# A change to a kernel

A Trainium2 kernel in Tile. Each change is traced through the code before it is run; then its result is given, and at the end why.

## The inputs

From the reference program:

~~~python
D_MODEL = 1024
BATCH = 1
SEQ = 512
DEPTH = 2
D_MIX = D_MODEL
W_CONV = D_MIX // 4
W_GLA = D_MIX // 4
W_MLA = D_MIX // 4
W_CFM = D_MIX // 4
SC_WIDTH = 3
GLA_HEADS = 4
GLA_DV = W_GLA // GLA_HEADS
GLA_DK = GLA_DV // 2
GLA_LOWRANK = 16
GLA_TAU = 16.0
GLA_CHUNK = 64
MLA_HEADS = 4
MLA_V_DIM = W_MLA // MLA_HEADS
MLA_NOPE = 64
MLA_ROPE = 32
MLA_Q_RANK = 256
MLA_KV_RANK = 128
ROPE_BASE = 10000.0
Q_BLOCK = 128
CFM_WIDTH = 31
D_FF = 2816
FFN_CONV_WIDTH = 3
DN_ALPHA = (2.0 * DEPTH) ** 0.25
DN_BETA = (8.0 * DEPTH) ** -0.25
EPS = 1e-5
SPLIT_SIZES = (
    W_CONV, W_CONV, W_CONV,
    GLA_HEADS * GLA_DK, GLA_HEADS * GLA_DK, W_GLA, W_GLA,
    GLA_LOWRANK, GLA_LOWRANK,
    MLA_Q_RANK, MLA_KV_RANK, MLA_ROPE,
    2 * W_CFM,
)
D_IN = sum(SPLIT_SIZES)
CHUNK = 64
N_MEM = 256
ROPE_THETA = 10000.0
LN_EPS = 1e-5
POOL_GROUPS = 4
POOL_GROUP_DIM = 128
POOL_WINDOWS = (2, 4, 8, 16)
POOL_WIDTH = POOL_GROUPS * POOL_GROUP_DIM
ATT_HEADS = 8
ATT_HEAD_DIM = 64
def setup_inputs(seed=0):
    out = dict(first_inputs(seed))
    for name, value in second_inputs(seed + 1).items():
        if name != "x":
            out[name + "_2"] = value
    return out
def setup_inputs(seed=0):
    import zlib
    import numpy as np
    out = dict(_drawn_inputs(seed))
    spreads = {}
    factors = {'b_gla_a': 5.862,
     'g_gla_head': 10.802,
     'g_mla_q': 5.06,
     'g_cfm_ln': 16.157,
     'b_cfm_ln': 11.242,
     'b_in_2': 6.198,
     'pool_scale_2': 8.989}
    for name, (base, spread) in spreads.items():
        noise = np.random.default_rng([zlib.crc32(name.encode()), seed]).standard_normal(out[name].shape)
        drawn = base * np.exp(spread * noise) if base else spread * noise
        out[name] = __import__('jax').numpy.asarray(drawn.astype(out[name].dtype))
    for name, factor in factors.items():
        out[name] = (out[name] * factor).astype(out[name].dtype)
    return out
~~~

## The kernel

This version passes the check below. Parts that the changes do not touch are left out, as marked.

~~~python
import itertools
import math
from contextlib import ExitStack, contextmanager
import numpy as np
import concourse.bass as bass
import concourse.tile as tile
from concourse import mybir
from concourse.bass import ds
F32 = mybir.dt.float32
FR = mybir.dt.float32r
I32 = mybir.dt.int32
U8 = mybir.dt.uint8
AF = mybir.ActivationFunctionType
OP = mybir.AluOpType
AX = mybir.AxisListType
PSUM = bass.MemoryType.PSUM
DRAM = bass.MemoryType.DRAM
S = 512
D = 1024
NT = 4
EPS = 1e-5
ALPHA = math.sqrt(2.0)
FF = 2816
FT = 22
FFN_PARTS = (6, 4, 4, 4, 4)
# ... lines 26 to 32 stand in the diff
    out = np.zeros((128, k, len(cols)), w.dtype)
    on = cols >= 0
    out[:, :, on] = w.reshape(k, 128, -1)[:, :, cols[on]].transpose(1, 0, 2)
    return out.reshape(128, -1)
def tok_units(w, c, kp):
    blk = w[kp * 256:(kp + 1) * 256, c * 512:(c + 1) * 512]
    return blk.reshape(2, 128, 512).transpose(1, 0, 2).reshape(128, 1024)
def stack(units):
    return np.stack(units)
def cols(v):
    return v.reshape(-1, 128).T
def rng(a, n):
    return list(range(a, a + n))
def layout(i):
    A = {}
    f = lambda n: np.asarray(i[n])
    A["x"] = f("x").reshape(S, D)
# ... lines 50 to 57 left out
    for l in range(2):
        w = f("w_in")[l]
        o = {}
        at = 0
# ... lines 62 to 102 left out
        for c in range(2):
            v.append(f("w_sc_conv")[l][:, 128 * c:128 * c + 128].T)
        v += [cols(f("g_mla_q")[l]), cols(f("g_mla_kv")[l])]
        for c in range(2):
            v.append(f("w_cfm_dw")[l][:, 128 * c:128 * c + 128].T)
        v += [cols(f("g_cfm_ln")[l]), cols(f("b_cfm_ln")[l]), cols(f("g_branch")[l])]
        v.append(f("w_ffn_dw")[l].reshape(3, 44, 128).transpose(2, 1, 0).reshape(128, 132))
# ... lines 110 to 113 left out
    A["mem"] = np.ascontiguousarray(f("mem_2")[0].T.reshape(8, 128, 256).transpose(1, 0, 2).reshape(128, 2048))
    for l in range(2):
# ... lines 116 to 118 left out
        at = 0
# ... lines 120 to 127 left out
        for a in ([o["iq"] + 128 * j for j in range(4)] + [o["mq"] + 128 * j for j in range(4)]
                  + [o["u"] + 128 * j for j in range(4)]):
            units.append(fm(a))
            bias.append(b[a:a + 128])
        units += [tok_units(wv, 0, kp) for kp in range(4)]
        for j in range(4):
            for n in ("q", "k"):
                units.append(fm(o[n] + 128 * j))
                bias.append(b[o[n] + 128 * j:][:128])
        units.append(np.zeros_like(units[0]))
        A[f"xwin{l}"] = stack(units)
        units = []
        for n in (2, 0, 1):
            for j in range(8):
                a = o["g"] + 1024 * n + 128 * j
                units.append(fm(a))
                bias.append(b[a:a + 128])
# ... lines 145 to 152 left out
        for n in (2, 0, 1):
            wb = f("w_br_2")[l][n]
            units += [np.concatenate([fm_unit(wb, rng(128 * m, 128)), fm_unit(wb, rng(128 * m + 128, 128))], 1)
# ... lines 156 to 168 left out
def shape_constants():
# ... lines 170 to 173 left out
    for lv in (0, 1, 2, 4, 8, 16, 32, 64):
        if lv == 0:
            m.append(p[:, None] == p[None, :])
        else:
            m.append((p[:, None] // (2 * lv) == p[None, :] // (2 * lv)) & (p[:, None] // lv != p[None, :] // lv))
    c["gmask"] = np.concatenate(m[1:], 1).astype(np.float32)
    c["tri"] = (p[:, None] < p[None, :]).astype(np.float32)
# ... lines 181 to 196 left out
    c["iota"] = np.broadcast_to(p.astype(np.float32), (128, 128))
    cnt = np.zeros((1, 64), np.float32)
    for g in range(4):
        cnt[0, 16 * g:16 * g + 16] = 1.0 / np.minimum(np.arange(16) + 1, 2 << g)
    c["rcnt"] = np.broadcast_to(cnt, (128, 64))
    return c
def merge(*chains):
    live = [[g, float(total), 0.0] for g, total in chains]
# ... lines 205 to 221 left out
class Lane:
    def __init__(self, net, name, ps=0, w=0, v=0):
        self.net, self.name, self.np, self.nw, self.nv = net, name, ps, w, v
        self.pp, self.ps = net.pp, net.ps
    def tile(self, shape, dt, tag, bufs):
        net = self.net
        return self.pp.tile(list(shape), dt, tag=self.name + tag, bufs=bufs, name=net.nm(self.name + tag))
    def P(self, shape=(128, 512), bufs=None):
        net = self.net
        return self.ps.tile(list(shape), F32, tag=self.name + "P", bufs=bufs or self.np, name=net.nm(self.name + "P"))
    def w(self, shape=(128, 512), dt=F32):
        return self.tile(shape, dt, "w", self.nw)
    def v(self, shape=(128, 256), dt=F32):
        return self.tile(shape, dt, "v", self.nv)
    def s(self, shape, dt=F32):
        n = int(np.prod(shape[1:]))
        return self.tile(shape, dt, *(("s16", 12) if n <= 16 else ("s64", 4)))
    def d(self):
        return self.tile((128, 128), F32, "d", 2)
class Net:
    def __init__(self, tc, A, out, ctx, dump=None):
        self.tc, self.nc, self.A, self.out, self.ctx = tc, tc.nc, A, out, ctx
        self.dump = (lambda n, a: dump(self, n, a)) if dump else (lambda *a: None)
        P = lambda name, bufs, **k: ctx.enter_context(tc.tile_pool(name=name, bufs=bufs, **k))
# ... lines 246 to 254 left out
        self.ones = self.cst.tile([128, 128], F32, name="ones")
# ... lines 256 to 260 left out
    def part(self, name):
        outer = getattr(self, "pp", None)
        with self.tc.tile_pool(name=name, bufs=1, reuse_waits="tile") as self.pp:
            yield
        self.pp = outer
    @contextmanager
    def phase(self, name):
        with self.part(name), self.tc.tile_pool(name=name + "_ps", bufs=1, space=PSUM, reuse_waits="tile") as self.ps:
            yield
    def const(self, name, w, pool=None):
        t = (pool or self.cst).tile([128, w], F32, name="c_" + name)
        self.nc.sync.dma_start(t, self.A[name])
        return t
    def nm(self, s):
        self.n += 1
        return f"{s}_{self.n}"
    def g8(self, dt=F32, shape=(128, 4, 512)):
        return self.g8p.tile(list(shape), dt, tag="g8", name=self.nm("g"))
# ... lines 279 to 286 left out
    def mm3(self, ps, a, b, start, stop):
        mm = self.nc.tensor.matmul
        mm(ps, a[0], b[0], start=start, stop=False)
        mm(ps, a[0], b[1], start=False, stop=False)
        mm(ps, a[1], b[0], start=False, stop=stop)
# ... lines 292 to 294 left out
    def rsqrt(self, L, v, n, scale=1.0, add=EPS):
        ve = self.nc.vector
# ... lines 297 to 302 left out
        ve.tensor_scalar(x, v, scale, add, op0=OP.mult, op1=OP.add)
        i = L.s([128, n], I32)
        ve.tensor_scalar(i, x.bitcast(I32), 1, None, op0=OP.logical_shift_right)
# ... lines 306 to 308 left out
        for _ in range(3):
# ... lines 310 to 327 left out
    def ln_norm(self, L, t, gb, spill=None):
# ... lines 329 to 336 left out
        nm = L.s([128, 1])
        nc.vector.scalar_tensor_tensor(nm, mv[:, 0:1], -1.0, r, op0=OP.mult, op1=OP.mult)
        for c in range(2):
            cs = slice(c * 512, c * 512 + 512)
            tmp = L.w()
# ... lines 342 to 374 left out
        ps = L.P()
# ... lines 376 to 379 left out
        ps = [l.P() for l in lanes]
# ... lines 381 to 410 left out
    def tokfinal(self, L, st, lhs, kt, first, done, turn=None):
# ... lines 412 to 430 left out
        ps = L.P((128, NT))
# ... lines 432 to 435 left out
        return self.rsqrt(L, ps, NT, scale=1.0 / n)
    def feat_rsqrt(self, L, sq, n):
        nc = self.nc
        r = self.feat_r(L, sq, n)
        R = L.P()
# ... lines 441 to 451 left out
        ve = nc.vector
# ... lines 453 to 472 left out
        ve.tensor_tensor(out=a, in0=a, in1=m, op=OP.add)
# ... lines 474 to 514 left out
    def mixers_(self, l, x):
        nc = self.nc
        ve, ac = nc.vector, nc.scalar
        A = Lane(self, "A", ps=2)
        G = Lane(self, "G", ps=2, w=5, v=11)
        M = Lane(self, "M", ps=2, w=7, v=5)
        C = Lane(self, "C", w=4)
        C.P = A.P
        LN = Lane(self, "N", w=2)
        LN.P = G.P
        V = self.pp.tile([128, 85], F32, tag="vec", bufs=1, name=self.nm("vec"))
# ... lines 526 to 528 left out
        ve.tensor_scalar(w_dw, w_dw, 0.5, None, op0=OP.mult)
        gh = self.row(G, f"gh{l}", 256)
        ve.tensor_scalar(gh, gh, 0.5, None, op0=OP.mult)
# ... lines 532 to 537 left out
        ps = fst[0]
# ... lines 539 to 541 left out
        tmp = M.w()
        ve.tensor_tensor(out=kr[64:96], in0=ps[64:96], in1=self.trig[64:96], op=OP.mult)
        ve.tensor_tensor(out=tmp[64:96], in0=ps[96:128], in1=self.trig[96:128], op=OP.mult)
        ve.tensor_tensor(out=kr[64:96], in0=kr[64:96], in1=tmp[64:96], op=OP.add)
# ... lines 546 to 552 left out
        ac.activation(e, e, AF.Exp, scale=-1.0)
        ac.activation(e, e, AF.Ln, bias=1.0)
        ve.scalar_tensor_tensor(e, z, 0.0, e, op0=OP.min, op1=OP.subtract)
        q, k = G.w(), G.w()
        ps = fst[1]
        ac.activation(q, ps, AF.Copy, scale=32 ** -0.5)
        ps = fst[2]
# ... lines 560 to 573 left out
        def pad():
            return self.pp.tile([128, S + 30], F32, tag="pad", bufs=3, name=self.nm("pad"))
        def projections():
            for c in range(2):
# ... lines 578 to 580 left out
                th = C.w()
# ... lines 582 to 611 left out
        rs, ys, gb, nx = {}, {}, [], []
# ... lines 613 to 615 left out
        def convolutions():
# ... lines 617 to 632 left out
            P = C.P()
# ... lines 634 to 640 left out
            R = self.feat_rsqrt(C, sq, 256)
            y = branch(3)
            for c in range(2):
                ve.scalar_tensor_tensor(u[c], u[c], g_cl[:, c:c + 1], R, op0=OP.mult, op1=OP.mult)
                ve.tensor_scalar(u[c], u[c], b_cl[:, c:c + 1], None, op0=OP.add)
                th = C.w()
# ... lines 647 to 723 left out
        self.nc.scalar.activation(hi, src, AF.Copy, scale=g)
        self.nc.vector.scalar_tensor_tensor(lo, src, g, hi.bitcast(F32), op0=OP.mult, op1=OP.subtract)
    def gla_scores(self, L, q, k, dec):
        nc = self.nc
        ve, ac, po = nc.vector, nc.scalar, nc.gpsimd
        T = 1.0 / 16.0
# ... lines 730 to 751 left out
        while m < S:
            if m < 128:
                Q, K = L.w(), L.w()
            else:
# ... lines 756 to 758 left out
                Q, K = qk[:, 2 * i], qk[:, 2 * i + 1]
# ... lines 760 to 768 left out
            else:
                K = k
            if m < 128:
                diag(Q, K, lv)
            else:
                far.append((m // 128, Q, K))
            if 2 * m < S:
                n = S // (2 * m)
                bc = lambda a: a.to_broadcast([128, n, m])
# ... lines 778 to 781 left out
                ac.copy(nf[:, :, 0], fp[:, :, 0])
                po.tensor_tensor(out=nb[:, :, 0], in0=bs[:, :, 0], in1=bc(btr), op=OP.add)
                ac.copy(nb[:, :, 1], bs[:, :, 1])
# ... lines 785 to 789 left out
                else:
                    po.tensor_tensor(out=ns[:, :, 0], in0=fs[:, :, 0], in1=bc(ftr), op=OP.add)
                    ac.copy(ns[:, :, 1], fs[:, :, 1])
                    po.tensor_tensor(out=np_[:, :, 1], in0=bp[:, :, 1], in1=bc(btl), op=OP.add)
                    ac.copy(np_[:, :, 0], bp[:, :, 0])
# ... lines 795 to 800 left out
    def gla_out(self, L, t, ATd, far, gv, gm):
        nc = self.nc
        ve, ac = nc.vector, nc.scalar
        ss = L.s([128, 4])
        ss_t = [t ^ 1] + ([2, 3] if t < 2 else [0, 1])
        at = self.g8(shape=(128, 4, 384))
        for h in range(4):
            r = slice(32 * h, 32 * h + 32)
            ps = L.P((128, 384))
            for i, s in enumerate(ss_t):
                _, Q, K = far[min(i, 1)]
                nc.tensor.matmul(ps[:, i * 128:(i + 1) * 128], K[r, s * 128:(s + 1) * 128],
                                 Q[r, t * 128:(t + 1) * 128], start=True, stop=True, tile_position=(32 * h, 0))
            ac.copy(at[:, h], ps)
            yield 0.7
        ps = L.P((128, 256))
# ... lines 817 to 827 left out
        ve.tensor_reduce(out=ss, in_=sq, op=OP.add, axis=AX.X)
        ve.tensor_tensor(out=gm[t], in0=ps, in1=gm[t], op=OP.mult)
        r = self.rsqrt(L, ss, 4, scale=1.0 / 64)
        o = gm[t].rearrange("p (a b) -> p a b", a=4)
        ve.tensor_tensor(out=o, in0=o, in1=r.unsqueeze(2).to_broadcast([128, 4, 64]), op=OP.mult)
    def softmax(self, L, src, mx, scale, P):
        nc = self.nc
        nm = L.s([128, 1])
        nc.vector.tensor_scalar(nm, mx, -scale, None, op0=OP.mult)
        sm = L.s([128, 1])
        nc.scalar.activation(P, src, AF.Exp, bias=nm, scale=scale, accum_out=sm)
        r = L.s([128, 1])
        nc.vector.reciprocal(r, sm)
        return r
    def mla(self, L, wm, cq, ckv, kr, g_q, g_kv, attended):
        nc = self.nc
        ve, ac = nc.vector, nc.scalar
        R = self.feat_rsqrt(L, [self.square(L, a) for a in cq], 256)
# ... lines 846 to 848 left out
        R = self.feat_rsqrt(L, [self.square(L, ckv)], 128)
        ve.scalar_tensor_tensor(ckv, ckv, g_kv, R, op0=OP.mult, op1=OP.mult)
        yield 1
        Q, K = self.g8(), self.g8()
        T = self.trig
        v = []
        for t in range(NT):
# ... lines 856 to 858 left out
            ac.copy(vt, ps)
            v.append(vt)
        yield 1
        def queries(h):
# ... lines 863 to 866 left out
            ac.copy(Q[0:64, h], ps[0:64])
            tmp = L.w()
            ve.tensor_tensor(out=Q[64:96, h], in0=ps[64:96], in1=T[64:96], op=OP.mult)
            ve.tensor_tensor(out=tmp[64:96], in0=ps[96:128], in1=T[96:128], op=OP.mult)
            ve.tensor_tensor(out=Q[64:96, h], in0=Q[64:96, h], in1=tmp[64:96], op=OP.add)
        def keys(h):
            ps = L.P()
            nc.tensor.matmul(ps, wm[:, 1, h * 64:h * 64 + 128], ckv, start=True, stop=True)
            for j in range(2):
                ac.copy(K[0:64, h + j], ps[64 * j:64 * j + 64])
# ... lines 877 to 884 left out
        def scores(i):
# ... lines 886 to 890 left out
            ve.reduce_max(out=mx, in_=ps, axis=AX.X)
            r = self.softmax(L, ps, mx, 96 ** -0.5, PP[i])
            ve.tensor_scalar(PP[i], PP[i], r, None, op0=OP.mult)
        def turn(i):
            pt = self.ps.tile([128, 4, 128], F32, tag="T", bufs=1, name=self.nm("T"))
# ... lines 896 to 898 left out
            ac.copy(PT[i], pt)
        def attend(i):
            t, h = divmod(i, 4)
            if h == 0:
                O[t] = self.ps.tile([128, 2, 128], F32, tag="O", bufs=1, name=self.nm("O"))
# ... lines 904 to 909 left out
        for _ in pipeline(16, scores, turn, attend):
# ... lines 911 to 914 left out
    def ffn_(self, l, x):
        nc = self.nc
        ve, ac = nc.vector, nc.scalar
        A = Lane(self, "A", ps=4, w=8)
        B = Lane(self, "B", ps=4, w=3)
        V = self.pp.tile([128, 132], F32, tag="vec", bufs=1, name=self.nm("vec"))
# ... lines 921 to 924 left out
        for part, n in enumerate(FFN_PARTS):
            hid = []
            for m in range(m0, m0 + n):
                cv = []
                for half in range(2):
                    if m == 0 and half == 0:
                        first = self.fm_first([A] * 4, [up.next() for _ in range(4)], x, B)
# ... lines 932 to 934 left out
                    ac.activation(acc, ps, AF.Copy, scale=V[:, o + 1:o + 2])
# ... lines 936 to 939 left out
                    cv.append(acc)
                th = A.w()
                ac.activation(th, cv[0], AF.Tanh, scale=0.5)
                ve.scalar_tensor_tensor(th, th, 1.0, cv[0], op0=OP.add, op1=OP.mult)
                ve.tensor_tensor(out=th, in0=th, in1=cv[1], op=OP.mult)
                if len(hid) % 2 == 0:
                    pair = self.g8(FR)
                i = len(hid) % 2
                hid.append((pair[:, 2 * i], pair[:, 2 * i + 1]))
                self.split(hid[-1][0], hid[-1][1], th)
# ... lines 950 to 952 left out
            else:
                gb = self.ln_rows(2 + 2 * l)
                nx = self.new_x()
                self.hd = self.dram.tile([S, D], F32, name=self.nm("hd"))
                self.tokfinal(B, dn, lhs, n, False, lambda t: self.ln_norm(B, t, gb, self.hd),
                              lambda t: self.to_feat(B, t, nx))
                for t in (2, 3):
                    self.leave(t, nx)
            m0 += n
        return nx
    def block2_consts(self):
        nc = self.nc
# ... lines 965 to 971 stand in the diff
            nc.sync.dma_start(wr, self.A["wr"])
            self.wr = [self.blk.tile([128, 8, 16], FR, name=f"wr{i}") for i in range(2)]
            self.split(self.wr[0], self.wr[1], wr.rearrange("p (k e) -> p k e", k=8))
# ... lines 975 to 980 stand in the diff
            self.cos2 = self.blk.tile([128, S], F32, name="cos2")
            self.sin2 = self.blk.tile([128, S], F32, name="sin2")
            self.angles(L, "pos2", 3, 4, None, self.cos2)
            self.angles(L, "pos2", 3, None, 5, self.sin2)
            self.xd = self.dram.tile([S, D], F32, name="xd")
            self.yd = self.dram.tile([2 * S, D], F32, name="yd")
    def rotary(self, L, ps, bias, out):
        nc = self.nc
        a = L.w()
        nc.scalar.activation(a, ps, AF.Identity, bias=bias)
# ... lines 991 to 999 left out
    def mixing_(self, l, x):
        nc = self.nc
        ve, ac = nc.vector, nc.scalar
        A = Lane(self, "A", ps=2)
        B = Lane(self, "B", ps=1, w=6)
        I = Lane(self, "I", ps=3, w=4)
        I.Ps = I.P
        V = self.pp.tile([128, 49], F32, tag="vec", bufs=1, name=self.nm("vec"))
        nc.sync.dma_start(V, self.A[f"xvec{l}"])
        bias = lambda i: V[:, i:i + 1]
        hb = self.pp.tile([128, 24], F32, tag="hb", bufs=1, name=self.nm("hb"))
        ve.tensor_scalar(hb, V[:, 21:45], 0.5, None, op0=OP.mult)
        kept = lambda tag, n=512: self.pp.tile([128, n], F32, tag=tag, bufs=1, name=self.nm(tag))
# ... lines 1013 to 1017 left out
        raw = self.g8(shape=(128, 8, 256))
        nc.sync.dma_start(raw, self.A["mem"])
        mem = [self.g8(FR, (128, 8, 256)) for _ in range(2)]
# ... lines 1021 to 1024 left out
        ps = self.fm(A, st.next(), x)
        ik = B.w()
        ac.activation(ik, ps, AF.Identity, bias=bias(0))
# ... lines 1028 to 1030 left out
        iw = self.pp.tile([128, NT, 8], F32, tag="iw", bufs=1, name=self.nm("iw"))
        ac.activation(iw, tp[:, :, 64:72], AF.Copy, scale=8 ** -0.5)
        ik2 = kept("ik")
        self.rotary(B, ps, bias(0), ik2)
        ac.copy(ik2[64:128], ik2[0:64])
# ... lines 1036 to 1039 left out
        bm = (self.g8(FR), self.g8(FR))
        bp = (self.g8(FR), self.g8(FR))
        v = self.g8()
        queries = {}
        def projections():
            for h in range(4):
                mq = H.w()
# ... lines 1047 to 1053 left out
        with self.part(f"xmem{l}"):
            H = Lane(self, "H", w=4, v=6)
            H.P = I.P
            merge((self.index(I, iq, ik2, iw, mb), 8), (projections(), 12),
                  (self.memory(H, kv, queries, bm), 18))
        acc = [self.g8(), self.g8()]
        bst, gst = self.stream(f"wbr{l}"), self.stream(f"xgate{l}")
        bd = [self.pp.tile([128, NT, S], FR, tag="bd%d" % i, bufs=1, name=self.nm("bd")) for i in range(2)]
        qk = {}
        def heads():
            for j in range(4):
                q, k = (self.pp.tile([128, S], F32, tag=n, bufs=2, name=self.nm(n)) for n in "qk")
# ... lines 1066 to 1070 left out
        def gates(n, br, out=None):
            for m in range(8):
                ps = self.fm(A, gst.next(), x)
                th = B.w()
                ac.activation(th, ps, AF.Tanh, bias=hb[:, 8 * n + m:8 * n + m + 1], scale=0.5)
# ... lines 1076 to 1083 left out
                if n == 0:
                    ve.scalar_tensor_tensor(a, th, 1.0, ps, op0=OP.add, op1=OP.mult)
                else:
                    ve.scalar_tensor_tensor(th, th, 1.0, ps, op0=OP.add, op1=OP.mult)
                    if out is None:
                        nc.gpsimd.tensor_tensor(out=a, in0=a, in1=th, op=OP.add)
                    else:
                        ve.tensor_tensor(out=th, in0=a, in1=th, op=OP.add)
                        hi, lo = self.xk(out, m)
                        ac.activation(hi, th, AF.Copy, scale=0.5)
                        ve.scalar_tensor_tensor(lo, th, 0.5, hi.bitcast(F32), op0=OP.mult, op1=OP.subtract)
# ... lines 1095 to 1103 left out
    def merged(self, l, m, logits):
        nc = self.nc
        A = Lane(self, "A", ps=2)
        N = Lane(self, "N", ps=2, w=4)
        R = Lane(self, "R", ps=1)
        self.reload()
        ost = self.stream(f"xwout{l}")
        gb = self.ln_rows(5 + 2 * l)
        lhs = lambda k0: (lambda k, t: self.xk(m, k0 + k, slice(t * 128, t * 128 + 128)))
        self.tokfinal(A, ost, lhs(0), 4, True, lambda t: None)
        x = self.new_x()
        lg = R.P((128, NT, NE))
        def turn(t):
            self.to_feat(N, t, x)
            for k in range(8):
                self.mm3(lg[:, t, :], self.xk(x, k, slice(t * 128, t * 128 + 128)),
                         (self.wr[0][:, k], self.wr[1][:, k]), k == 0, k == 7)
# ... lines 1121 to 1127 stand in the diff
        ve.memset(mb[0], 0.0)
        ve.memset(mb[0][0:64, 64:128], NEG)
        for t in range(1, NT):
            n = 128 * (t + 1)
            sc = mb[t]
            for h in range(8):
                r = slice(64 * (h % 2), 64 * (h % 2) + 64)
                ps = L.P((128, n))
                nc.tensor.matmul(ps, iq[r, h // 2, t * 128:(t + 1) * 128], ik2[r, :n], start=True, stop=True)
                rel = L.w()
                ac.activation(rel[:, :n], ps, AF.Relu, scale=0.125)
                if h == 0:
                    ve.tensor_scalar(sc, rel[:, :n], iw[:, t, 0:1], None, op0=OP.mult)
                else:
                    ve.scalar_tensor_tensor(sc, rel[:, :n], iw[:, t, h:h + 1], sc, op0=OP.mult, op1=OP.add)
                if h % 4 == 3:
                    yield 1
            ve.memset(sc[0:64, n - 64:n], -2e38)
            for i in range(16):
                m8 = L.s([128, 8])
                ve.max(m8, sc)
                ve.match_replace(sc, m8, sc, -3e38)
                if i % 8 == 7:
                    yield 1
            ve.tensor_scalar(sc, sc, -3e38, NEG, op0=OP.not_equal, op1=OP.mult)
    def memory_kv(self, L, l, mem):
        nc = self.nc
        ac = nc.scalar
# ... lines 1156 to 1158 left out
        for h in range(4):
# ... lines 1160 to 1164 left out
            ac.copy(mk[:, h], ps)
        vp = [L.P() for _ in range(2)]
# ... lines 1167 to 1174 left out
        for t in range(2):
            ac.copy(kv[:, 2 + t], vp[t])
        return kv
    def memory(self, L, kv, queries, br):
        nc = self.nc
        ve, ac = nc.vector, nc.scalar
        mk = kv[:, 0:2].rearrange("p a (b c) -> p (a b) c", b=2)
        PP, PT, O = {}, {}, {}
        def scores(i):
# ... lines 1184 to 1188 left out
            ve.reduce_max(out=mx, in_=ps, axis=AX.X)
            r = self.softmax(L, ps, mx, 128 ** -0.5, PP[i])
            ac.activation(PP[i], PP[i], AF.Copy, scale=r)
        def turn(i):
            pt = self.ps.tile([128, 2, 128], F32, tag="T", bufs=1, name=self.nm("T"))
# ... lines 1194 to 1196 left out
            ac.copy(PT[i], pt)
        def attend(i):
            h, t = divmod(i, NT)
            if t == 0:
                O[h] = self.ps.tile([128, S], F32, tag="O", bufs=1, name=self.nm("O"))
# ... lines 1202 to 1208 left out
        for i, _ in enumerate(pipeline(16, scores, turn, attend)):
# ... lines 1210 to 1212 left out
    def pool(self, L, g, ps, bias, V, pw, br):
        nc = self.nc
        ve, ac = nc.vector, nc.scalar
        win = 2 << g
        u = L.w()
        ac.activation(u, ps, AF.Identity, bias=bias)
# ... lines 1219 to 1226 left out
        ve.scalar_tensor_tensor(d, s, 1.0 / win, u, op0=OP.mult, op1=OP.subtract)
        e = L.s([128, 16])
        ve.tensor_tensor(out=e[:, :win], in0=s[:, :win], in1=self.rcnt[:, 16 * g:16 * g + win], op=OP.mult)
        ve.tensor_tensor(out=d[:, :win], in0=e[:, :win], in1=u[:, :win], op=OP.subtract)
        ps = L.P()
        nc.tensor.matmul(ps, pw[:, g * 128:(g + 1) * 128], d, start=True, stop=True)
        sc = V[:, 45 + g:46 + g]
        ac.activation(br[0][:, g], ps, AF.Copy, scale=sc)
        ve.scalar_tensor_tensor(br[1][:, g], ps, sc, br[0][:, g].bitcast(F32), op0=OP.mult, op1=OP.subtract)
    def attention(self, L, qk, v, mb, br):
        nc = self.nc
        ve, ac = nc.vector, nc.scalar
        PP, PT, O = {}, {}, {}
        def scores(i):
# ... lines 1241 to 1246 left out
            sm = L.w()[:, :n]
            mx = L.s([128, 1])
            ve.tensor_tensor_reduce(sm, ps, mb[t], op0=OP.add, op1=OP.max, scale=1.0, scalar=-3e38, accum_out=mx)
            rr = self.softmax(L, sm, mx, 0.125, sm)
            ve.tensor_scalar(sm, sm, rr, None, op0=OP.mult)
            PP[i] = sm
        def turn(i):
            t = i % 4
            pt = self.ps.tile([128, t + 1, 128], F32, tag="T", bufs=1, name=self.nm("T"))
            for s in range(t + 1):
                nc.tensor.transpose(pt[:, s, :], PP[i][:, s * 128:(s + 1) * 128], self.ident)
            PT[i] = self.pp.tile([128, 4, 128], F32, tag="PT", bufs=2, name=self.nm("PT"))
            ac.copy(PT[i][:, :t + 1], pt)
        def attend(i):
            j, hh, t = i // 8, i // 4 % 2, i % 4
            h = 2 * j + hh
            if i % 8 == 0:
                O[j] = self.ps.tile([128, S], F32, tag="O", bufs=1, name=self.nm("O"))
            for s in range(t + 1):
                nc.tensor.matmul(O[j][64 * hh:64 * hh + 64, t * 128:(t + 1) * 128], v[:, s, h * 64:(h + 1) * 64],
                                 PT[i][:, s, :], start=s == 0, stop=s == t, tile_position=(0, 64 * hh))
            if i % 8 == 7:
                self.split(br[0][:, j], br[1][:, j], O[j])
        while 0 not in qk:
            yield None
        for i, _ in enumerate(pipeline(32, scores, turn, attend)):
# ... lines 1273 to 1394 stand in the diff
        self.nc.gpsimd.indirect_dma_start(out=xg, out_offset=None, in_=self.xd,
                                          in_offset=bass.IndirectOffsetOnAxis(ap=idx[:, 1, e:e + 1], axis=0),
                                          bounds_check=S - 1, oob_is_err=False)
    def turn(self, L, xg):
        xt = L.tile((128, 2, 8, 128), FR, "xt", 1)
        for half in range(2):
            ps = L.P((128, 4, 128))
            for j in range(4):
                k = half * 4 + j
                self.nc.tensor.transpose(ps[:, j, :], xg[:, k * 128:(k + 1) * 128], self.ident)
            self.split(xt[:, 0, half * 4:half * 4 + 4], xt[:, 1, half * 4:half * 4 + 4], ps)
        return xt
    def up(self, L, st, xt):
        nc = self.nc
        ve, ac = nc.vector, nc.scalar
# ... lines 1410 to 1418 left out
        ac.activation(a, ph[0], AF.Tanh, scale=0.5)
        ve.scalar_tensor_tensor(a, a, 1.0, ph[0], op0=OP.add, op1=OP.mult)
        ve.tensor_tensor(out=a, in0=ph[1], in1=a, op=OP.mult)
        return a
    def down(self, L, st, a, idx, e):
        nc = self.nc
        ve, ac = nc.vector, nc.scalar
        ps = L.P((128, 4, 128))
        for k in range(4):
            nc.tensor.transpose(ps[:, k, :], a[:, k * 128:(k + 1) * 128], self.ident)
        hi, lo = L.tile((128, 4, 128), FR, "hi", 1), L.tile((128, 4, 128), FR, "lo", 1)
        ac.activation(hi, ps, AF.Copy, scale=0.5)
        ve.scalar_tensor_tensor(lo, ps, 0.5, hi.bitcast(F32), op0=OP.mult, op1=OP.subtract)
        y = L.tile((128, D), F32, "y", 1)
        for c in range(2):
            ps = L.P()
            for kp in range(2):
                u = st.next()
                for j in range(2):
                    k = 2 * kp + j
                    self.mm3(ps, (hi[:, k], lo[:, k]), tuple(a[:, j * 512:(j + 1) * 512] for a in u), k == 0, k == 3)
            ac.activation(y[:, c * 512:(c + 1) * 512], ps, AF.Copy, scale=idx[:, 2, e:e + 1].bitcast(F32))
        nc.gpsimd.indirect_dma_start(out=self.yd,
                                     out_offset=bass.IndirectOffsetOnAxis(ap=idx[:, 0, e:e + 1], axis=0),
                                     in_=y, in_offset=None, bounds_check=2 * S - 1, oob_is_err=False)
    def moe(self, l, lg, last):
# ... lines 1445 to 1451 stand in the diff
            if next(turns) in range(WIDE, WIDE + EXTRA):
                return self.g8(shape=(128, 2, D)), nc.sync
            return self.wide.tile([128, 2, D], F32, tag="wide", bufs=WIDE, name=self.nm("wide")), nc.sync
        us, ds_ = Stream(self, self.A[f"wmoeu{l}"], wide=wide), Stream(self, self.A[f"wmoed{l}"], wide=wide)
        xg = self.g8(shape=(128, 2, D))
        nc.gpsimd.memset(xg, 0.0)
        for e in range(2):
            self.gather(xg[:, e], idx, e)
        xt, a = self.turn(T, xg[:, 0]), None
        for e in range(NE):
            nxt = self.up(H, us, xt)
            if e + 1 < NE:
                xt = self.turn(T, xg[:, (e + 1) % 2])
            if e + 2 < NE:
                self.gather(xg[:, e % 2], idx, e + 2)
            if e > 0:
                self.down(Y, ds_, a, idx, e - 1)
            a = nxt
        self.down(Y, ds_, a, idx, NE - 1)
        self.overflow(L, (T, H, Y, wide), l, xg[:, 0], info)
        gb = self.ln_rows(6 + 2 * l)
        self.hd = self.dram.tile([S, D], F32, name=self.nm("hd"))
        x = None if last else self.new_x()
        for t in range(NT):
            yy = self.wide.tile([128, 2, D], F32, tag="wide", bufs=WIDE, name=self.nm("yy"))
# ... lines 1477 to 1481 left out
            self.ln_norm(H, t, gb, None if last else self.hd)
# ... lines 1483 to 1485 left out
    def overflow(self, L, lanes, l, xg, info):
        nc = self.nc
        ve = nc.vector
        E, g, r, xs, xe, ctr, n = info
        rv = nc.values_load(n[0:1, 0:1], min_val=0, max_val=7)
        with self.tc.For_i(0, rv, 1):
            a, sel = L.s([128, 16]), L.s([128, 16])
            ve.tensor_scalar(a, xs, ctr, None, op0=OP.is_le)
            ve.scalar_tensor_tensor(sel, xe, ctr, a, op0=OP.is_gt, op1=OP.mult)
            ei = L.s([128, 1])
            ve.tensor_tensor(out=a, in0=sel, in1=self.iota[:, 0:16], op=OP.mult)
            ve.reduce_sum(out=ei, in_=a, axis=AX.X)
            eint = L.s([128, 1], I32)
            ve.tensor_copy(eint, ei)
            base = L.s([128, 1])
            ve.scalar_tensor_tensor(a, xs, ctr, sel, op0=OP.subtract, op1=OP.mult)
            ve.reduce_sum(out=base, in_=a, axis=AX.X)
# ... lines 1503 to 1509 stand in the diff
                ve.tensor_scalar(rr, r[j], base, None, op0=OP.subtract)
                for t in range(NT):
                    X = L.s([128, 2])
                    ve.tensor_copy(X[:, 0:1], self.dp1[:, 4 * j + t:4 * j + t + 1])
                    ve.tensor_copy(X[:, 1:2], g[j][:, t:t + 1])
                    oh = L.d()
                    ve.tensor_scalar(oh, self.iota, rr[:, t:t + 1], on[:, t:t + 1], op0=OP.is_equal, op1=OP.mult)
                    nc.tensor.matmul(T, oh, X, start=(j, t) == (0, 0), stop=(j, t) == (1, NT - 1))
            idx = self.slots(L, T, 1)
            e = nc.sync.value_load(eint[0:1, 0:1], min_val=0, max_val=NE - 1)
            T, H, Y, wide = lanes
            self.gather(xg, idx, 0)
            a = self.up(H, Stream(self, self.A[f"wmoeu{l}"], e * 8, wide), self.turn(T, xg))
            self.down(Y, Stream(self, self.A[f"wmoed{l}"], e * 4, wide), a, idx, 0)
            ve.tensor_scalar(ctr, ctr, 1.0, None, op0=OP.add)
    def run(self, upto=99):
# ... lines 1526 to 1529 left out
        with self.part("block1"):
            self.blk = self.pp
# ... lines 1532 to 1540 left out
    def run2(self, x, upto):
        with self.part("block2"):
            self.blk = self.pp
            self.block2_consts()
            for l in range(2):
                m = self.mixing(l, x)
                with self.part(f"wide{l}"):
                    self.wide = self.pp
                    lg = self.pp.tile([128, NT, NE], F32, tag="lg", bufs=1, name=self.nm("lg"))
                    with self.phase(f"xout{l}"):
                        self.merged(l, m, lg)
                    if upto == 101 + 10 * l:
                        return self.finish()
                    with self.phase(f"moe{l}"):
                        x = self.moe(l, lg, l == 1)
# ... lines 1556 to 1561 left out
class Stream:
    def __init__(self, net, src, base=None, wide=None):
        self.net, self.src, self.base, self.wide, self.i = net, src, base, wide, 0
    def load(self, n):
        net, i = self.net, self.i
        queue = net.nc.sync
        if n == 1:
            raw = net.rawp.tile([128, 1, 1024], F32, tag="raw", name=net.nm("raw"))
        else:
            raw, queue = self.wide()
# ... lines 1572 to 1574 left out
    def next(self):
        net = self.net
        n = 2 if self.wide else 1
        if self.i % n == 0:
            self.raw = self.load(n)
        raw = self.raw[:, self.i % n]
        self.i += 1
        hi = net.ringp.tile([128, 1024], FR, tag="hi", name=net.nm("hi"))
        lo = net.ringp.tile([128, 1024], FR, tag="lo", name=net.nm("lo"))
        net.split(hi, lo, raw)
        return hi, lo
def body(tc, A, out, upto=99, dump=None):
    with ExitStack() as ctx:
        Net(tc, A, out, ctx, dump).run(upto)
def kernel(**inputs):
# ... lines 1590 to 1593 left out
    A = {n: nc.dram_tensor("in_" + n, a.shape, mybir.dt.from_np(a.dtype), kind="ExternalInput").ap()
         for n, a in arrays.items()}
    out = nc.dram_tensor("out_0", (S, D), F32, kind="ExternalOutput").ap()
# ... lines 1597 to 1599 left out
    return r.results[0]["out_0"].reshape(1, S, D)
~~~

## The check

Each version is built for the chip and then run in the instruction-level simulator with its race detector on. The run must end, and the outputs must be finite and agree with the reference within bounds. A version can fail by a data race, a semaphore race, a deadlock, NaN or inf, wrong values, a read of memory that it has not written, or a refusal by the build. The simulator fills memory that was never written with NaN and refuses most reads of bytes that still belong to an earlier tile. Tile gives a tile its slot at its first write; tiles of one tag take their slots in the order in which the code first writes them, while other ready work may be reordered; a deadlock over slots is found when the kernel is built. The race detector takes semaphore waits and drains, with what follows from them, as order. Queue order serves between TensorE's matmuls and transposes, except in the row-tile case below; on another engine it does not order a compute instruction's write after an earlier compute instruction's read, whatever the distance. It also counts as data races, when nothing orders them, two engines on one PSUM bank and 32-partition quadrant, reads included; two matmuls from different row tiles of one tiling mode into one bank and quadrant; and two Pool instructions in which different Q7 cores both read or both write the same 16 partitions, the cores being counted from each operand's start partition. A wait on an engine's compute instruction covers its earlier compute instructions. Most reads of SBUF or PSUM bytes last written under another tensor's name are refused, padding included.

## Change 1, to the kernel above

~~~diff
--- before.py
+++ after.py
@@ -26,7 +26,7 @@
 NE = 16
 NEG = -1.0e30
 WIDE = 4
-EXTRA = 6
+EXTRA = 8
 def fm_unit(w, cols):
     k = w.shape[0] // 128
     cols = np.asarray(cols)
@@ -965,7 +965,11 @@
         with self.phase("c2"):
             L = Lane(self, "L", w=8)
             self.perm = self.const("perm", 128, self.blk)
-            self.tri = self.const("tri", 128, self.blk)
+            tri = L.w((128, 128))
+            nc.sync.dma_start(tri, self.A["tri"])
+            self.tri, self.one_r = (self.blk.tile([128, 128], FR, name=n) for n in ("tri_r", "one_r"))
+            nc.vector.tensor_copy(self.tri, tri)
+            nc.vector.tensor_copy(self.one_r, self.ones)
             self.iota = self.const("iota", 128, self.blk)
             self.rcnt = self.const("rcnt", 64, self.blk)
             wr = L.w((128, 128))
@@ -975,6 +979,12 @@
             self.rb = self.blk.tile([128, 16], F32, name="rb")
             src = self.A["rbias"]
             nc.sync.dma_start(self.rb, bass.AP(tensor=src.tensor, offset=src.offset, ap=[[0, 128], [1, 16]]))
+            self.rank = self.blk.tile([128, 2, 4], F32, name="rank")
+            for j in range(2):
+                nc.vector.tensor_scalar(self.rank[:, j], self.iota[:, 0:4], float(j - 3), None, op0=OP.add)
+            self.ahead = [self.blk.tile([128, 16, 4 + i], F32, name=f"ahead{i}") for i in (1, 2, 3)]
+            for a in self.ahead:
+                nc.vector.memset(a, 0.0)
             self.dp1 = self.blk.tile([128, 8], F32, name="dp1")
             for j in range(8):
                 nc.vector.tensor_scalar(self.dp1[:, j:j + 1], self.rc[:, 6:7], float(128 * j + 1), None, op0=OP.add)
@@ -1121,7 +1131,7 @@
         self.tokfinal(A, ost, lhs(4), 4, False, lambda t: self.ln_norm(N, t, gb, self.xd), turn)
         for t in (2, 3):
             turn(t)
-        nc.scalar.copy(logits, lg)
+        nc.scalar.activation(logits, lg, AF.Tanh, scale=0.5)
     def index(self, L, iq, ik2, iw, mb):
         nc = self.nc
         ve, ac = nc.vector, nc.scalar
@@ -1273,122 +1283,122 @@
             yield 1
             while i + 1 < 32 and (i + 1) // 8 not in qk:
                 yield None
-    def route(self, L, l, lg):
-        nc = self.nc
+    def route(self, L, l, th):
+        nc = self.nc
+        ve = nc.vector
+        tt = lambda o, a, b, op: ve.tensor_tensor(out=o, in0=a, in1=b, op=op)
+        stt = ve.scalar_tensor_tensor
         kt = lambda shape: self.pp.tile([128] + shape, F32, tag="keep%d" % len(shape), bufs=5, name=self.nm("keep"))
-        ve, ac = nc.vector, nc.scalar
-        tt = lambda o, a, b, op: ve.tensor_tensor(out=o, in0=a, in1=b, op=op)
-        rt = lambda shape: L.tile([128] + shape, F32, "rt", 10)
-        s = rt([NT, 16])
-        ac.activation(s, lg, AF.Tanh, scale=0.5)
-        ve.tensor_scalar(s, s, 0.5, 0.5, op0=OP.mult, op1=OP.add)
-        bi = rt([NT, 16])
+        rt = lambda shape: L.tile([128] + shape, F32, "rt", 9)
+        s, bi = rt([NT, 16]), rt([NT, 16])
+        ve.tensor_scalar(s, th, 0.5, 0.5, op0=OP.mult, op1=OP.add)
         tt(bi, s, self.rb.unsqueeze(1).to_broadcast([128, NT, 16]), OP.add)
-        v4 = bi.rearrange("p t (g e) -> p (t g) e", e=4)
-        sm = [L.s([128, 16]) for _ in range(5)]
-        a, b, c, d = (v4[:, :, i] for i in range(4))
-        tt(sm[0], a, b, OP.max)
-        tt(sm[1], a, b, OP.min)
-        tt(sm[2], c, d, OP.max)
-        tt(sm[3], c, d, OP.min)
-        tt(sm[4], sm[0], sm[2], OP.max)
-        tt(sm[0], sm[0], sm[2], OP.min)
-        tt(sm[1], sm[1], sm[3], OP.max)
-        tt(sm[0], sm[0], sm[1], OP.max)
+        v = bi.rearrange("p t (g e) -> p (t g) e", e=4)
+        pair = bi.rearrange("p t (x a) -> p (t x) a", a=2)
+        hi, lo = rt([NT * 4, 2]), rt([NT * 4, 2])
+        m1, m2, m3 = (L.s([128, 16]) for _ in range(3))
+        flat = lambda a: a.rearrange("p x a -> p (x a)")
+        tt(flat(hi), pair[:, :, 0], pair[:, :, 1], OP.max)
+        tt(flat(lo), pair[:, :, 0], pair[:, :, 1], OP.min)
+        D = self.ahead
+        tt(m1, hi[:, :, 0], hi[:, :, 1], OP.max)
+        tt(m2, hi[:, :, 0], hi[:, :, 1], OP.min)
+        tt(m3, lo[:, :, 0], lo[:, :, 1], OP.max)
+        for i in (1, 2, 3):
+            tt(D[i - 1][:, :, i:4], v[:, :, 0:4 - i], v[:, :, i:4], OP.is_ge)
+        tt(m2, m2, m3, OP.max)
+        diff = [rt([NT * 4, 4]) for _ in range(3)]
+        for i in (1, 2):
+            tt(diff[i - 1], D[i - 1][:, :, 0:4], D[i - 1][:, :, i:4 + i], OP.subtract)
         gs = L.s([128, NT, 4])
-        tt(gs.rearrange("p t g -> p (t g)"), sm[4], sm[0], OP.add)
-        i4 = self.iota[:, 0:4].unsqueeze(1).to_broadcast([128, NT, 4])
-        def first_max(val):
-            m = L.s([128, NT])
-            ve.reduce_max(out=m, in_=val, axis=AX.X)
-            e = L.s([128, NT, 4])
-            tt(e, val, m.unsqueeze(2).to_broadcast([128, NT, 4]), OP.not_equal)
-            e2 = L.s([128, NT, 4])
-            ve.scalar_tensor_tensor(e2, e, 100.0, i4, op0=OP.mult, op1=OP.add)
-            m2 = L.s([128, NT])
-            ve.tensor_reduce(out=m2, in_=e2, op=OP.min, axis=AX.X)
-            o = L.s([128, NT, 4])
-            tt(o, i4, m2.unsqueeze(2).to_broadcast([128, NT, 4]), OP.is_equal)
-            return o
-        og = first_max(gs)
-        tmp = rt([NT, 4, 4])
-        ogb = og.unsqueeze(3).to_broadcast([128, NT, 4, 4])
-        tt(tmp, bi.rearrange("p t (g e) -> p t g e", e=4), ogb, OP.mult)
-        wb = L.s([128, NT, 4])
-        ve.tensor_reduce(out=wb, in_=tmp.rearrange("p t g e -> p t e g"), op=OP.add, axis=AX.X)
-        o1 = first_max(wb)
-        wb2 = L.s([128, NT, 4])
-        ve.scalar_tensor_tensor(wb2, o1, -1e30, wb, op0=OP.mult, op1=OP.add)
-        o2 = first_max(wb2)
-        E, sc = [], []
-        for o in (o1, o2):
-            e = kt([NT, 16])
-            tt(e.rearrange("p t (g e) -> p t g e", e=4), ogb, o.unsqueeze(2).to_broadcast([128, NT, 4, 4]), OP.mult)
-            t = rt([NT, 16])
-            tt(t, e, s, OP.mult)
-            v = L.s([128, NT])
-            ve.reduce_sum(out=v, in_=t, axis=AX.X)
-            E.append(e)
-            sc.append(v)
+        tt(gs.rearrange("p t g -> p (t g)"), m1, m2, OP.add)
+        tt(diff[2], D[2][:, :, 0:4], D[2][:, :, 3:7], OP.subtract)
+        m = L.s([128, NT])
+        ve.reduce_max(out=m, in_=gs, axis=AX.X)
+        tt(diff[0], diff[0], diff[1], OP.add)
+        e1 = L.s([128, NT, 4])
+        tt(e1, gs, m.unsqueeze(2).to_broadcast([128, NT, 4]), OP.not_equal)
+        tt(diff[0], diff[0], diff[2], OP.add)
+        i4 = self.iota[:, 0:4].unsqueeze(1)
+        e2 = L.s([128, NT, 4])
+        stt(e2, e1, 100.0, i4.to_broadcast([128, NT, 4]), op0=OP.mult, op1=OP.add)
+        rank = lambda k: self.rank[:, k:k + 1, :].to_broadcast([128, 16, 4])
+        top = [rt([NT * 4, 4]) for _ in range(3)]
+        tt(top[0], diff[0], rank(1), OP.is_le)
+        m = L.s([128, NT])
+        ve.tensor_reduce(out=m, in_=e2, op=OP.min, axis=AX.X)
+        for j in range(2):
+            tt(top[1 + j], diff[0], rank(j), OP.is_equal)
+        og = L.s([128, NT, 4])
+        tt(og, i4.to_broadcast([128, NT, 4]), m.unsqueeze(2).to_broadcast([128, NT, 4]), OP.is_equal)
+        ogb = og.rearrange("p t g -> p (t g)").unsqueeze(2).to_broadcast([128, 16, 4])
+        both = L.tile([128, 5, 16], FR, "both", 1)
+        ve.tensor_scalar(both[:, 4], self.iota[:, 0:16], 0.0, None, op0=OP.mult)
+        grp = lambda a: a.rearrange("p t (g e) -> p (t g) e", e=4)
+        tt(grp(both[:, 0:4]), top[0], ogb, OP.mult)
+        E = [kt([NT, 16]) for _ in range(2)]
+        for j in range(2):
+            tt(grp(E[j]), top[1 + j], ogb, OP.mult)
+        rk = L.P((128, 5, 16))
+        mm = nc.tensor.matmul
+        mm(rk, self.tri, both, start=True, stop=False)
+        for t in range(NT):
+            mm(rk[:, t + 1:5], self.one_r, both[:, t:t + 1].to_broadcast([128, 4 - t, 16]), start=False, stop=t == NT - 1)
+        t = [rt([NT, 16]) for _ in range(2)]
+        sc = [L.s([128, NT]) for _ in range(2)]
+        for j in range(2):
+            tt(t[j], E[j], s, OP.mult)
+        for j in range(2):
+            ve.reduce_sum(out=sc[j], in_=t[j], axis=AX.X)
         wsum = L.s([128, NT])
         tt(wsum, sc[0], sc[1], OP.add)
+        X = [L.tile([128, NT, 32], F32, "X", 2) for _ in range(2)]
+        wide = lambda a: a.unsqueeze(2).to_broadcast([128, NT, 16])
+        for j in range(2):
+            tt(X[j][:, :, 0:16], E[j], wide(self.dp1[:, 4 * j:4 * j + 4]), OP.mult)
+        r = [kt([NT]) for _ in range(2)]
+        t = [rt([NT, 16]) for _ in range(2)]
+        for j in range(2):
+            tt(t[j], E[j], rk[:, 0:4], OP.mult)
         ve.reciprocal(wsum, wsum)
+        for j in range(2):
+            ve.reduce_sum(out=r[j], in_=t[j], axis=AX.X)
         g = [kt([NT]) for _ in range(2)]
         for j in range(2):
             tt(g[j], sc[j], wsum, OP.mult)
-        both = rt([NT, 16])
-        tt(both, E[0], E[1], OP.add)
-        rk = L.P((128, 5, 16))
-        for t in range(NT):
-            for u in range(t):
-                nc.tensor.matmul(rk[:, t, :], self.ones, both[:, u], start=u == 0, stop=False)
-            nc.tensor.matmul(rk[:, t, :], self.tri, both[:, t], start=t == 0, stop=True)
-        for t in range(NT):
-            nc.tensor.matmul(rk[:, 4, :], self.ones, both[:, t], start=t == 0, stop=t == NT - 1)
-        r = []
         for j in range(2):
-            t = rt([NT, 16])
-            tt(t, E[j], rk[:, 0:4], OP.mult)
-            v = kt([NT])
-            ve.reduce_sum(out=v, in_=t, axis=AX.X)
-            r.append(v)
+            tt(X[j][:, :, 16:32], E[j], wide(g[j]), OP.mult)
+        T = L.P((128, 32))
+        for j in range(2):
+            for t in range(NT):
+                oh = L.d()
+                ve.tensor_scalar(oh, self.iota, r[j][:, t:t + 1], None, op0=OP.is_equal)
+                mm(T, oh, X[j][:, t], start=(j, t) == (0, 0), stop=(j, t) == (1, NT - 1))
+        idx = self.slots(L, T, 16)
         cnt = L.s([128, 16])
         ve.tensor_copy(cnt, rk[:, 4, :])
         t16 = lambda name: self.pp.tile([128, 16], F32, name=f"{name}{l}")
         nx, xs, xe, one = t16("nx"), t16("xs"), t16("xe"), t16("one")
         ve.tensor_scalar(nx, cnt, 128.5, None, op0=OP.is_gt)
         for c in (256.5, 384.5):
-            ve.scalar_tensor_tensor(nx, cnt, c, nx, op0=OP.is_gt, op1=OP.add)
+            stt(nx, cnt, c, nx, op0=OP.is_gt, op1=OP.add)
         ve.memset(one, 1.0)
         ve.tensor_tensor_scan(xe, one, nx, 0.0, op0=OP.mult, op1=OP.add)
-        ve.tensor_tensor(out=xs, in0=xe, in1=nx, op=OP.subtract)
+        tt(xs, xe, nx, OP.subtract)
         ctr = self.pp.tile([128, 1], F32, name=f"ctr{l}")
         ve.memset(ctr, 0.0)
         n = self.pp.tile([128, 1], I32, name=f"nblk{l}")
         ve.tensor_copy(n, xe[:, 15:16])
-        T = L.P((128, 32))
-        for j in range(2):
-            for t in range(NT):
-                X = L.s([128, 32])
-                ve.tensor_scalar(X[:, 0:16], E[j][:, t], self.dp1[:, 4 * j + t:4 * j + t + 1], None, op0=OP.mult)
-                ve.tensor_scalar(X[:, 16:32], E[j][:, t], g[j][:, t:t + 1], None, op0=OP.mult)
-                oh = L.d()
-                ve.tensor_scalar(oh, self.iota, r[j][:, t:t + 1], None, op0=OP.is_equal)
-                nc.tensor.matmul(T, oh, X, start=(j, t) == (0, 0), stop=(j, t) == (1, NT - 1))
-        return self.slots(L, T, 16), (E, g, r, xs, xe, ctr, n)
+        return idx, (E, g, r, xs, xe, ctr, n)
     def slots(self, L, T, n):
         ve = self.nc.vector
-        k = {"tag": "slot%d" % n, "bufs": 1}
-        dv = L.s([128, n])
-        ve.tensor_copy(dv, T[:, 0:n])
-        a = L.s([128, n])
-        ve.tensor_scalar(a, dv, 0.0, 65536.0, op0=OP.is_equal, op1=OP.mult)
-        di = L.s([128, n])
-        ve.scalar_tensor_tensor(di, dv, -1.0, a, op0=OP.add, op1=OP.add)
-        ve.tensor_scalar(a, dv, 512.5, -512.0, op0=OP.is_gt, op1=OP.mult)
-        out = self.pp.tile([128, 3, n], I32, name=self.nm("slots"), **k)
-        ve.tensor_copy(out[:, 0], di)
-        ve.tensor_tensor(out=out[:, 1], in0=di, in1=a, op=OP.add)
+        out = self.pp.tile([128, 3, n], I32, name=self.nm("slots"), tag="slot%d" % n, bufs=1)
+        none, second, d = (L.s([128, n]) for _ in range(3))
+        ve.tensor_scalar(none, T[:, 0:n], 0.0, 65536.0, op0=OP.is_equal, op1=OP.mult)
+        ve.tensor_scalar(second, T[:, 0:n], 512.5, -512.0, op0=OP.is_gt, op1=OP.mult)
+        ve.scalar_tensor_tensor(d, T[:, 0:n], -1.0, none, op0=OP.add, op1=OP.add)
+        ve.tensor_tensor(out=out[:, 1], in0=d, in1=second, op=OP.add)
+        ve.tensor_copy(out[:, 0], d)
         ve.tensor_copy(out[:, 2].bitcast(F32), T[:, n:2 * n])
         return out
     def gather(self, xg, idx, e):
@@ -1445,7 +1455,7 @@
         nc = self.nc
         ve, ac = nc.vector, nc.scalar
         L = Lane(self, "L", ps=1)
-        T, H, Y = Lane(self, "T", ps=2), Lane(self, "H", ps=2, w=4), Lane(self, "Y", ps=3)
+        T, H, Y = Lane(self, "T", ps=2), Lane(self, "H", ps=2, w=3), Lane(self, "Y", ps=3)
         idx, info = self.route(L, l, lg)
         turns = itertools.count()
         def wide():
@@ -1503,7 +1513,7 @@
             ve.tensor_scalar(base, base, -128.0, 128.0, op0=OP.mult, op1=OP.add)
             T = L.P((128, 2))
             for j in range(2):
-                m = L.tile([128, NT, 16], F32, "rt", 10)
+                m = L.tile([128, NT, 16], F32, "rt", 9)
                 ve.tensor_tensor(out=m, in0=E[j], in1=sel.unsqueeze(1).to_broadcast([128, NT, 16]), op=OP.mult)
                 on, rr = L.s([128, NT]), L.s([128, NT])
                 ve.reduce_sum(out=on, in_=m, axis=AX.X)
~~~

### Trace

1. The diff in order.
 - `EXTRA` 6→8: two more wide weight loads go to `g8` tiles.
 - `block2_consts`: `tri` goes through an `L.w` tile into FR `self.tri`; new FR `one_r`, `rank` [128,2,4], `ahead` [128,16,5/6/7] zeroed.
 - `merged`: the logits copy becomes a Tanh with scale 0.5, out of the PSUM tile `lg`.
 - `route`: rewritten. Tags `Lrt` (10→9), `Ls16`, `Lboth`, `LX`, `Ld`, `keep*`, PSUM tag `LP`. The `cnt` block now follows `T` and `self.slots(L, T, 16)`.
 - `slots`: reads `T` directly in PSUM; `none`, `second`, `d` from `L.s`.
 - `moe`: `H` w 4→3. `overflow`: `m` in `rt` with 9 bufs.

2. Constants. `tri` is loaded by DMA and then copied; `one_r` is copied from `self.ones`, whose fill is left out but which the passing code already reads as ones. `self.rank` reads `self.iota[:, 0:4]`, loaded before it. The `ahead` tiles are set to 0 over their whole width, so the columns that `tt(D[i - 1][:, :, i:4], ...)` does not write hold 0. For i=3 the slice `3:7` is within width 7. New bytes per partition are 512 for `one_r`, 32 for `rank` and (5+6+7)·16·4 = 1152 for `ahead`. `X` adds 2·512 bytes, and H's dropped `w` slot gives back 2048. Growth is small; a total cannot be formed from the printed lines.

3. Tanh in `merged`. `route` now computes `s = 0.5*th + 0.5`, which is the former sigmoid. `lg` is read from PSUM by ScalarE as the copy read it, so the function alone differs. Same values.

4. Ranking arithmetic. For element e, `D[i-1][:, :, 0:4]` at column e holds [v(e-i) >= v(e)] (0 for e<i), and `i:4+i` at e holds [v(e) >= v(e+i)] (0 beyond the group, since columns 4.. stay zero). The sum over i is (earlier elements not smaller) minus (later elements not larger). The true rank is the earlier ones with value >= plus the later ones greater, and the latter is (3-e) minus the later ones <=. So rank = diff + 3 - e, and rank = j gives diff = e - 3 + j, which is `self.rank[:, j]` = iota + (j-3). `is_le` against rank(1) gives the top two. Ties go to the earlier index, as in the old `first_max`. Values are right.

5. `rk`. The first matmul covers all five 16-column rows with `start=True`; `both[:, 4]` is iota·0 = 0, so row 4 starts at zero. t=0 adds ones·both[0] to rows 1..4; t=2 adds both[2] to rows 3..4; t=3 adds both[3] to row 4 alone. Row 3 therefore holds tri·both[3] + both[0..2], and row 4 the totals. By the Trainium skill's PSUM page, a matmul without `first_mm` adds where the written-bit is set; the first matmul set it over all 80 columns. Zeros and ones are exact in FR. Only the final instruction carries `stop`, which that page says has no observable effect. No fault in the sums.

6. `rt` with 9 slots. First writes run s, bi, hi, lo, diff0, diff1, diff2, top0, top1, top2, then two `t` pairs. At top2, the tenth, are nine slots held? `bi`'s last readers are the `is_ge` comparisons; `hi` and `lo` end at m1..m3; diff1 and diff2 end at the two additions. Live are s, diff0, top0, top1: five slots are free, if the pool takes any free one. Would strict rotation want `s`'s slot? The old code settles this. There `og` was `Ls16` number 11 and `o2` number 23, with 12 slots and `og` read after `o2`; strict rotation would have locked it. So free slots serve, and nine suffice.

7. The reordered tail, with one PSUM slot. `L = Lane(self, "L", ps=1)`, and `P` allocates `tag=self.name + "P", bufs=bufs or self.np`, so `LP` has one slot. `rk = L.P((128, 5, 16))` takes it. `T = L.P((128, 32))` must take the same slot at its first write, the matmul `mm(T, oh, X[j][:, t], ...)` at (0,0). That matmul cannot be placed until `rk` has been released, after all its accessors. The accessors of `rk` are the matmuls, the two products `tt(t[j], E[j], rk[:, 0:4], OP.mult)` and `ve.tensor_copy(cnt, rk[:, 4, :])`. This last now stands below `idx = self.slots(L, T, 16)`.

8. Could the scheduler move the `cnt` copy ahead of `T`? Its only data source is `rk`, so by data it is ready early. Its destination is `cnt = L.s([128, 16])`: n=16, tag `Ls16`. In `slots`, `none, second, d = (L.s([128, n]) ...)` with n=16 are also `Ls16`, and are first written in code before `cnt`. Tiles of one tag are first written in code order, so `cnt` must follow `none`, `second` and `d`.

9. Are those three free of `T`? `ve.tensor_scalar(none, T[:, 0:n], ...)`, `second` from `T[:, 0:n]`, `d` from `T[:, 0:n]`: each reads `T` at its first write, after all eight `T` matmuls. The chain closes: first `T` matmul ← release of `rk` ← copy into `cnt` ← first writes of `none`, `second`, `d` ← `T` matmuls. Free `Ls16` slots do not help, since the bar is order and not room. The old code copied `cnt` before it asked for `T`, and wrote its `X` and slot tiles afterwards, so no such chain existed. Nor could a different bank serve: `LP` is bound to one slot, and L 1 + T 2 + H 2 + Y 3 use all 8 banks.

10. Other places, briefly. `slots` reads one PSUM tensor per VectorE instruction, which the skill's PSUM page allows. `ve.tensor_tensor(out=out[:, 1], in0=d, in1=second)` has both inputs in SBUF. `LX` holds two live tiles for two slots. `Ld` cycles through two slots, each freed by its matmul. In `overflow`, `slots` with n=1 meets no later `rk` read. The `g8` slot count behind `EXTRA` = 8 is in a left-out line.

11. Weighing: the values are sound, and `rt` at nine was the other slot suspicion, which closes. The cycle of steps 7 to 9 holds on every schedule and is met when layer 0's `route` is scheduled, during the build, before any instruction runs. The forecast is a deadlock over slots.

Verdict before the run: it deadlocks (chance of passing: 4 in 100).

### Result

The version deadlocked.

~~~text
DeadlockException: Deadlock detected!
Tile raw_3786_18437 (needed by I-18438, InstDMACopy from kernel.py::1583) is waiting for a slot of tag 'raw' of pool 'raw' (bufs=3); all of that tag's slots are held by raw_3774_18341, raw_3778_18373, raw_3782_18405.
Tile hi_2998_15222 (needed by I-15224, InstTensorCopy from kernel.py::293) is waiting for a slot of tag 'hi' of pool 'ring' (bufs=4); all of that tag's slots are held by hi_2988_15178, hi_2990_15188, hi_2993_15200, hi_2995_15210.
Tile LP_2967_15100 (needed by I-15103, InstMatmult from kernel.py::1376) is waiting for a slot of tag 'LP' of pool 'moe0_ps' (bufs=1); all of that tag's slots are held by LP_2953_15065.
Tile Ld_2970_15107 (needed by I-15108, InstTensorScalarPtr from kernel.py::1375) is waiting for a slot of tag 'Ld' of pool 'moe0' (bufs=2); all of that tag's slots are held by Ld_2968_15101, Ld_2969_15104.
Tile wide_3084_15582 (needed by I-15583, InstDMACopy from kernel.py::1583) is waiting for a slot of tag 'wide' of pool 'wide0' (bufs=4); all of that tag's slots are held by wide_2997_15220, wide_3002_15242, wide_3065_15505, wide_3070_15527.
Tile g_3728_18214 (needed by I-18215, InstDMACopy from kernel.py::323) is waiting for a slot of tag 'g8' of pool 'g8' (bufs=11); all of that tag's slots are held by g_2847_14492, g_2848_14493, g_2981_15151, g_3013_15288, g_3018_15310, g_3023_15332, g_3028_15354, g_3042_15409, g_3048_15433, g_3055_15461, g_3060_15483.
If the tiles on a line above must be live at the same time, raise bufs= for their tag or give some of them another tag.
  line 1607, in kernel: with tile.TileContext(nc) as tc:
~~~

## Trying a fix

Steps 7 to 9 found it: `T`, LP_2967_15100, needed by matmul I-15103, waits on tag 'LP', bufs=1, held by `rk`, LP_2953_15065. The `cnt` copy, `rk`'s last reader, must precede `T`'s first matmul and take its `Ls16` slot before `none`, `second` and `d`.

~~~diff
--- before.py
+++ after.py
@@ -1369,4 +1369,6 @@
         for j in range(2):
             tt(X[j][:, :, 16:32], E[j], wide(g[j]), OP.mult)
+        cnt = L.s([128, 16])
+        ve.tensor_copy(cnt, rk[:, 4, :])
         T = L.P((128, 32))
         for j in range(2):
@@ -1376,6 +1378,4 @@
                 mm(T, oh, X[j][:, t], start=(j, t) == (0, 0), stop=(j, t) == (1, NT - 1))
         idx = self.slots(L, T, 16)
-        cnt = L.s([128, 16])
-        ve.tensor_copy(cnt, rk[:, 4, :])
         t16 = lambda name: self.pp.tile([128, 16], F32, name=f"{name}{l}")
         nx, xs, xe, one = t16("nx"), t16("xs"), t16("xe"), t16("one")
~~~

Every reader of `rk` now precedes `T`, and `cnt` comes before the three `Ls16` tiles that read `T`, so the cycle is gone. `cnt` stays live through `slots`, leaving ample room among twelve slots. Space and values do not change. What remains is a fault that the deadlock hid: eight `g8` loads beside `xg` fill all 11 slots, H has three `w` slots, and FR matmuls with broadcast operands have not run yet. None looks wrong. Chance of passing: 87 in 100.

The patched version passed the check.

The run confirms that no slot cycle is left and that the outputs agree within the check's bounds; the patched version was not run on a chip. The patch cures the fault and gives up only the place of the `cnt` copy below `slots`. The forecast says "eight `g8` loads beside `xg` fill all 11 slots": those are nine tiles, and the message lists two more, g_2847_14492 and g_2848_14493. No other printed place needs mending.

## Why change 1 failed

The deciding rule is the check's stated one: tiles of one tag are first written in the order in which the code writes them. A tile that is ready by its data can thus still queue within its own tag, and free slots do not help. Before the change `route` copied `cnt` out of `rk` before it asked for `T`, and wrote its later `Ls16` tiles afterwards, which protected these lines.

On a chip. The build stops while the instructions are being ordered, so no program exists and nothing reaches a chip.

The trace in hindsight. Steps 7 to 9 decided it and hold. Step 6 inferred from the old code that a tag takes any free slot; with `rt` still at nine, the patched version bears out that nine suffice. Its pass also supports the values in steps 2 to 5 and the `LX` and `Ld` counts of step 10, within the check. The `g8` count, left open in step 10 as a left-out line, is printed as 11; all are held in the message, yet the patched version passes with `EXTRA` at 8. Step 2's constants rested in part on the left-out fill of `self.ones`.

To carry over. When a reader of a tile is moved below a later tile that needs its slot, as the next tile of a one-slot tag always does, check that the reader's output does not queue, within its own tag, behind tiles whose first writes depend on that later tile, directly or through other instructions.
